# A change to a kernel

A Trainium2 kernel in Tile for eight cores. Each change is traced through the code before it is run; then its result is given, and at the end why.

## The reference

~~~python
import jax, jax.numpy as jnp
from jax import lax
import numpy as np
D_MODEL = 1024
BATCH = 1
SEQ = 1024
DEPTH = 1
CHUNK = 64
Q_BLOCK = 128
HEAD_DIM = 64
FOX_HEADS = 8
SB_HEADS = 8
FOX_WIDTH = FOX_HEADS * HEAD_DIM
SB_WIDTH = SB_HEADS * HEAD_DIM
MIX_WIDTH = FOX_WIDTH + SB_WIDTH
IN_SPLITS = (FOX_WIDTH, FOX_WIDTH, FOX_WIDTH, FOX_WIDTH, FOX_HEADS,
             SB_WIDTH, SB_WIDTH, SB_WIDTH, SB_WIDTH)
IN_WIDTH = 4 * FOX_WIDTH + FOX_HEADS + 4 * SB_WIDTH
DEEPNORM_ALPHA = (2.0 * DEPTH) ** 0.25
DEEPNORM_BETA = (8.0 * DEPTH) ** -0.25
LN_EPS = 1e-5
kernel_name = "hybrid_fox_stickbreaking_deepnorm_adaln"
def _layer_norm(x, gain=None, bias=None):
    xf = x.astype(jnp.float32)
    mu = jnp.mean(xf, axis=-1, keepdims=True)
    var = jnp.mean(jnp.square(xf - mu), axis=-1, keepdims=True)
    y = (xf - mu) * lax.rsqrt(var + LN_EPS)
    if gain is not None:
        y = y * gain.astype(jnp.float32) + bias.astype(jnp.float32)
    return y
def _split_columns(h):
    outs, off = [], 0
    for w in IN_SPLITS:
        outs.append(h[..., off:off + w])
        off += w
    return outs
def _to_heads(t, n_heads):
    b, s, _ = t.shape
    return t.reshape(b, s, n_heads, HEAD_DIM).transpose(0, 2, 1, 3)
def _from_heads(t):
    b, h, s, d = t.shape
    return t.transpose(0, 2, 1, 3).reshape(b, s, h * d)
def _fox_block(q, k, v, f_q, f_k, q_pos, k_pos):
    scale = HEAD_DIM ** -0.5
    s = jnp.einsum('bhqd,bhkd->bhqk', q, k).astype(jnp.float32) * scale
    s = s + (f_q[..., :, None] - f_k[..., None, :])
    causal = k_pos[None, :] <= q_pos[:, None]
    s = jnp.where(causal, s, -jnp.inf)
    p = jax.nn.softmax(s, axis=-1)
    return jnp.einsum('bhqk,bhkd->bhqd', p.astype(v.dtype), v)
def _stick_breaking_block(q, k, v, q_pos, k_pos):
    scale = HEAD_DIM ** -0.5
    z = jnp.einsum('bhqd,bhkd->bhqk', q, k).astype(jnp.float32) * scale
    strict = k_pos[None, :] < q_pos[:, None]
    log_beta = jax.nn.log_sigmoid(z)
    log_keep = jnp.where(strict, jax.nn.log_sigmoid(-z), 0.0)
    later = lax.cumsum(log_keep, axis=3, reverse=True) - log_keep
    w = jnp.where(strict, jnp.exp(log_beta + later), 0.0)
    return jnp.einsum('bhqk,bhkd->bhqd', w.astype(v.dtype), v)
def setup_float32(seed: int = 0) -> dict:
    key = jax.random.key(0)
    ks = jax.random.split(key, 16)
    x = jax.random.normal(ks[0], (BATCH, SEQ, D_MODEL), jnp.float32)
    c = jax.random.normal(ks[1], (BATCH, D_MODEL), jnp.float32)
    w_ada = jax.random.normal(ks[2], (DEPTH, D_MODEL, 3 * D_MODEL), jnp.float32) * (0.5 * D_MODEL ** -0.5)
    b_ada = 0.02 * jax.random.normal(ks[3], (DEPTH, 3 * D_MODEL), jnp.float32)
    col_scale = []
    for idx, w in enumerate(IN_SPLITS):
        is_value = idx in (2, 6)
        col_scale.append(jnp.full((w,), DEEPNORM_BETA if is_value else 1.0, jnp.float32))
    col_scale = jnp.concatenate(col_scale)
    w_in = jax.random.normal(ks[4], (DEPTH, D_MODEL, IN_WIDTH), jnp.float32) * (D_MODEL ** -0.5) * col_scale
    b_f = 2.0 + 0.5 * jax.random.normal(ks[5], (DEPTH, FOX_HEADS), jnp.float32)
    w_out = jax.random.normal(ks[6], (DEPTH, MIX_WIDTH, D_MODEL), jnp.float32) * (MIX_WIDTH ** -0.5) * DEEPNORM_BETA
    ln_g = 1.0 + 0.02 * jax.random.normal(ks[7], (DEPTH, D_MODEL), jnp.float32)
    ln_b = 0.02 * jax.random.normal(ks[8], (DEPTH, D_MODEL), jnp.float32)
    return {"x": x, "c": c, "w_ada": w_ada, "b_ada": b_ada, "w_in": w_in, "b_f": b_f,
            "w_out": w_out, "ln_g": ln_g, "ln_b": ln_b}
def reference_float32(x, c, w_ada, b_ada, w_in, b_f, w_out, ln_g, ln_b):
    dtype = x.dtype
    seq = x.shape[1]
    n_blocks = seq // Q_BLOCK
    pos = jnp.arange(seq, dtype=jnp.int32)
    for layer in range(DEPTH):
        mod = jax.nn.silu(c) @ w_ada[layer] + b_ada[layer]
        shift = mod[:, :D_MODEL]
        scale = mod[:, D_MODEL:2 * D_MODEL]
        gate = mod[:, 2 * D_MODEL:]
        u = (_layer_norm(x) * (1.0 + scale[:, None, :].astype(jnp.float32))
             + shift[:, None, :].astype(jnp.float32)).astype(dtype)
        h = u @ w_in[layer]
        fq, fk, fv, fg, ff, sq, sk, sv, sg = _split_columns(h)
        log_f = jax.nn.log_sigmoid(ff.astype(jnp.float32) + b_f[layer].astype(jnp.float32))
        f_cum = jnp.cumsum(log_f, axis=1).transpose(0, 2, 1)
        fq, fk, fv = _to_heads(fq, FOX_HEADS), _to_heads(fk, FOX_HEADS), _to_heads(fv, FOX_HEADS)
        sq, sk, sv = _to_heads(sq, SB_HEADS), _to_heads(sk, SB_HEADS), _to_heads(sv, SB_HEADS)
        fox_out, sb_out = [], []
        for i in range(n_blocks):
            qs, ke = i * Q_BLOCK, (i + 1) * Q_BLOCK
            q_pos, k_pos = pos[qs:ke], pos[:ke]
            fox_out.append(_fox_block(fq[:, :, qs:ke], fk[:, :, :ke], fv[:, :, :ke],
                                      f_cum[:, :, qs:ke], f_cum[:, :, :ke], q_pos, k_pos))
            sb_out.append(_stick_breaking_block(sq[:, :, qs:ke], sk[:, :, :ke], sv[:, :, :ke],
                                                q_pos, k_pos))
        y_fox = _from_heads(jnp.concatenate(fox_out, axis=2)) * jax.nn.silu(fg)
        y_sb = _from_heads(jnp.concatenate(sb_out, axis=2)) * jax.nn.silu(sg)
        y = jnp.concatenate([y_fox, y_sb], axis=-1) @ w_out[layer]
        resid = DEEPNORM_ALPHA * x.astype(jnp.float32) + gate[:, None, :].astype(jnp.float32) * y.astype(jnp.float32)
        x = _layer_norm(resid, ln_g[layer], ln_b[layer]).astype(dtype)
    return x
_drawn_inputs = setup_float32
def setup_float32(seed=0):
    import zlib
    import numpy as np
    out = dict(_drawn_inputs(seed))
    spreads = {}
    factors = {'b_ada': 8.0, 'b_f': 64.0, 'ln_g': 8.19, 'ln_b': 8.56}
    for name, (base, spread) in spreads.items():
        noise = np.random.default_rng([zlib.crc32(name.encode()), seed]).standard_normal(out[name].shape)
        drawn = base * np.exp(spread * noise) if base else spread * noise
        out[name] = __import__('jax').numpy.asarray(drawn.astype(out[name].dtype))
    for name, factor in factors.items():
        out[name] = (out[name] * factor).astype(out[name].dtype)
    return out
def setup_inputs():
    return {k: jnp.asarray(v).astype(jnp.bfloat16) for k, v in setup_float32(0).items()}
def reference(**inputs):
    out = reference_float32(**{k: v.astype(jnp.float32) for k, v in inputs.items()})
    return jax.tree.map(lambda v: v.astype(jnp.bfloat16), out)
~~~

## The kernel

This version passes the check below.

~~~python
import contextlib
from concourse import mybir
import concourse.bass as bass
from concourse import dve_ops
from concourse.libnrt import PhysicalAddress, get_dma_mask_from_physical, logical_to_physical_core_id
F32 = mybir.dt.float32
BF = mybir.dt.bfloat16
AF = mybir.ActivationFunctionType
ALU = mybir.AluOpType
ALPHA = 2.0 ** 0.25
EPS = 1e-5
NEG = -1e30
GROUPS = [list(range(8))]
PIECES = [(0, 512), (512, 768), (768, 1024)]
def input_shard_spec():
    cores = ("core_a", "core_b", "hbm")
    return {"c": (None, cores), "w_ada": (None, cores, None), "x": (None, cores, None)}
def kernel(tc, ins, outs):
    nc = tc.nc
    ET = mybir.EngineType
    with contextlib.ExitStack() as es:
        sb = es.enter_context(tc.sbuf_pool(name="sb", bufs=1))
        pa = es.enter_context(tc.psum_pool(name="pa", bufs=2))
        pb = es.enter_context(tc.psum_pool(name="pb", bufs=3))
        pc = es.enter_context(tc.psum_pool(name="pc", bufs=1))
        es.enter_context(tc.manual_schedule(engines={ET.PE, ET.Activation, ET.DVE, ET.SP, ET.Pool}))
        _body(tc, nc, ins, outs[0], sb, pa, pb, pc, es)
def _body(tc, nc, ins, out, sb, pa, pb, pc, es):
    x, c, w_ada, b_ada = ins["x"], ins["c"], ins["w_ada"], ins["b_ada"]
    w_in, b_f, w_out = ins["w_in"], ins["b_f"], ins["w_out"]
    ln_g, ln_b = ins["ln_g"], ins["ln_b"]
    V, A, G, PE, SP = nc.vector, nc.scalar, nc.gpsimd, nc.tensor, nc.sync
    def T(shape, dt, name):
        return sb.tile(shape, dt, name=name)
    def PA(name, dt=F32):
        return pa.tile([128, 2, 512], dt, name=name, tag="A")
    def PB(name, dt=F32):
        return pb.tile([128, 512], dt, name=name, tag="B")
    def PC(name, dt=F32):
        return pc.tile([128, 512], dt, name=name, tag="C")
    def after(ins_, on):
        tc.add_manual_dep(ins_.ins, on.ins.name,
                          mybir.DependencyInfo(mybir.DependencyClass.Sync, mybir.DependencyReason.DATA), reason="queue order")
    def mm(out_, lhsT, rhs, start, stop=True, skip=False, **kw):
        return PE.matmul(out_, lhsT=lhsT, rhs=rhs, start=start, stop=stop, skip_group_check=skip, **kw)
    ccol = T([128, 1], BF, "ccol")
    A.dma_start(out=ccol[:], in_=c[0:1, :].rearrange("o p -> p o"))
    xm = T([128, 1024], BF, "xm")
    for i in range(2):
        SP.dma_start(out=xm[:, i * 512:(i + 1) * 512], in_=x[0, :, i * 512:(i + 1) * 512])
    wa = T([128, 3072], BF, "wa")
    A.dma_start(out=wa[:, 1024:2048], in_=w_ada[0, :, 1024:2048])
    bada = T([24, 128], BF, "bada")
    A.dma_start(out=bada[:], in_=b_ada[0].rearrange("(t p) -> t p", p=128))
    W = T([128, 8, 513], BF, "W")
    goff = {0: (0, 2056), 1: (512, 2568), 2: (1536, 3592), 3: (1024, 3080)}
    def loadw(g, eng, id_):
        return [eng.dma_start(
            out=W[:, :, g * 128 + s * 64: g * 128 + (s + 1) * 64],
            in_=w_in[0, :, bass.ds(id_ * 64 + goff[g][s], 64)].rearrange("(t p) c -> p t c", p=128)) for s in range(2)]
    pid = SP.partition_id()
    loadw(3, SP, pid)
    SP.dma_start(out=W[:, :, 512:513], in_=w_in[0, :, bass.ds(pid + 2048, 1)].rearrange("(t p) c -> p t c", p=128))
    loadw(0, SP, pid)
    pieces = []
    for i, (a0, a1) in enumerate(PIECES):
        R = (a1 - a0) // 8
        nt = 128 // R
        pieces.append(dict(i=i, a0=a0, a1=a1, w=a1 - a0, h=a0 // 512, nj=a1 // 128, R=R, nt=nt, cw=1024 // nt,
                           Y=T([128, a1 - a0], BF, f"Y{i}"), ya=T([128, 8, R], BF, f"ya{i}"),
                           gat=T([128, 8, 1024 // nt], BF, f"gat{i}")))
    allcol = T([128, 8, 8], F32, "allcol")
    allsh = T([128, 8, 8], F32, "allsh")
    xd = nc.dram_tensor("xd", [8, 128, 1024], BF)
    allgate = T([128, 8, 8], F32, "allgate")
    uT = [T([128, 8, 2, 128], BF, f"uT{h}") for h in range(4)]
    gat2 = T([128, 8, 256], BF, "gatx")
    gat3 = T([128, 8, 512], BF, "gaty")
    gat4 = T([128, 8, 256], BF, "gatz")
    bufs = [allcol, allgate] + uT + [p["ya"] for p in pieces] + [p["gat"] for p in pieces] + [gat2, gat3, gat4, allsh, xd]
    SH, XD = len(bufs) - 2, len(bufs) - 1
    idb = T([128, 128], BF, "idb")
    G.memset(idb[:], 0.0)
    G.affine_select(idb[:], idb[:], pattern=[[-1, 128]], compare_op=ALU.not_equal, fill=1.0, base=0, channel_multiplier=1)
    mh = T([128, 1], F32, "mh")
    G.memset(mh[:], -0.5)
    cx = es.enter_context(tc.collective(replica_groups=GROUPS, shared_outs=[b_[:] for b_ in bufs], sems=len(bufs) + 1))
    def exchange(k, src, **pat):
        n_ = cx.remote_dma_broadcast_einops(bufs[k][:] if not 2 <= k < 6 else bufs[k][:].rearrange("p r t s -> p r (t s)"),
                                            src, remote_sem=cx.sems[k], **pat)
        return lambda: cx.wait_inc(cx.sems[k], n_, acquire=[bufs[k][:]])
    wrm = T([128, 512], BF, "wrm")
    V.memset(wrm[:], 0.0)
    qa = T([128, 1024], BF, "qa")
    ka = T([128, 1024], BF, "ka")
    qf = T([128, 1024], BF, "qf")
    kf = T([128, 1024], BF, "kf")
    qs = T([128, 1024], BF, "qs")
    ks = T([128, 1024], BF, "ks")
    VV = T([128, 8, 128], BF, "VV")
    for t_ in (ks[0:64, :], qf[64:128, :], kf[64:128, :]):
        V.memset(t_, 0.0)
    def warm(n, name):
        d_ = PA(name)[:, 0, :]
        for _ in range(n):
            mm(d_, wrm[:, 0:128], wrm[:], True)
    th = T([128, 1], F32, "th")
    cs = T([128, 1], BF, "cs")
    A.activation(th[:], ccol[:], AF.Tanh, scale=0.5)
    ones64 = T([128, 64], BF, "ones64")
    G.memset(ones64[:], 1.0)
    selS = T([128, 8, 32], BF, "selS")
    G.memset(selS[:], 1.0)
    G.affine_select(selS[:], selS[:], pattern=[[1, 8], [-1, 32]], compare_op=ALU.is_gt, fill=0.0, base=0, channel_multiplier=0)
    ML = T([128, 8, 128], BF, "ML")
    NL = T([128, 8, 128], BF, "NL")
    ctri = T([128, 128], F32, "ctri")
    onesf = T([128, 128], F32, "onesf")
    idf = T([128, 128], F32, "idf")
    selN = T([128, 128], BF, "selN")
    for t_, v_ in ((ML, 0.0), (NL, 0.0)):
        G.memset(t_[:].rearrange("p a b -> p (a b)").bitcast(F32), v_)
    for t_, v_ in ((ctri, 1.0), (onesf, 1.0), (idf, 0.0)):
        G.memset(t_[:], v_)
    G.memset(selN[64:96, :], 0.0)
    G.memset(selN[96:128, :], 1.0)
    st = T([128, 2, 6], F32, "st")
    mv = T([128, 2], F32, "mv")
    for i in range(2):
        V.bn_stats(st[:, i, :], xm[:, i * 512:(i + 1) * 512])
    V.scalar_tensor_tensor(cs[:], th[:], 1.0, ccol[:], op0=ALU.add, op1=ALU.mult)
    V.bn_aggr(mv[:], st[:].rearrange("p a b -> p (a b)"))
    ve1 = T([128, 1], F32, "ve1")
    rs1 = T([128, 1], F32, "rs1")
    V.tensor_scalar(ve1[:], mv[:, 1:2], EPS, None, op0=ALU.add)
    G.tensor_tensor(rs1[:], ve1[:], mh[:], op=ALU.pow)
    pm = PC("pm")
    for j in range(8, 16):
        mm(pm[:, j:j + 1], wa[:, j * 128:(j + 1) * 128], cs[:], j == 8, skip=True)
    warm(2, "warmt")
    nmr = T([128, 1], F32, "nmr")
    xn = T([128, 1024], BF, "xn")
    xnT = [T([128, 256], BF, f"xnT{h}") for h in range(4)]
    V.scalar_tensor_tensor(nmr[:], mv[:, 0:1], -1.0, rs1[:], op0=ALU.mult, op1=ALU.mult)
    A.activation(xn[:, 512:1024], xm[:, 512:1024], AF.Identity, bias=nmr[:, 0:1], scale=rs1[:, 0:1])
    V.tensor_scalar(xn[:, 0:256], xm[:, 0:256], mv[:, 0:1], rs1[:, 0:1], op0=ALU.subtract, op1=ALU.mult)
    colS, colH, colG = (T([128, 8], F32, f"col{k}") for k in range(3))
    colop = V.tensor_scalar(colS[:], pm[:, 8:16], 0.5, None, op0=ALU.mult)
    V.tensor_scalar(xn[:, 256:512], xm[:, 256:512], mv[:, 0:1], rs1[:, 0:1], op0=ALU.subtract, op1=ALU.mult)
    rcv_col = exchange(0, colS[:], repeat="R p f -> S p R f")
    rcv_u = []
    for h in range(4):
        tp = PB(f"tp{h}", BF)
        for t in range(2):
            PE.transpose(tp[:, t * 128:(t + 1) * 128], xn[:, (h * 2 + t) * 128:(h * 2 + t + 1) * 128], idb[:])
        ev = V.tensor_copy(xnT[h][:], tp[:, 0:256])
        rcv_u.append(exchange(2 + h, xnT[h][:], repeat="R p f -> S p R f"))
        if h == 0:
            after(SP.dma_start(out=wa[:, 0:1024], in_=w_ada[0, :, 0:1024]), ev)
    tpc = PC("tpc", BF)
    PE.transpose(tpc[:, 0:24], bada[:], idb[0:24, 0:24])
    bT = T([128, 24], F32, "bT")
    V.tensor_copy(bT[:], tpc[:, 0:24])
    def xrows():
        xf = xd.rearrange("r p c -> (r p) c")
        for p in pieces:
            R, cw = p["R"], p["cw"]
            for e in range(p["nt"]):
                SP.dma_start(out=p["xr"][e * R:(e + 1) * R, :], in_=xf[bass.ds(pid * R + p["a0"], R), e * cw:(e + 1) * cw])
    rcv_col()
    for r_ in rcv_u:
        r_()
    msum = T([128, 16], F32, "msum")
    V.tensor_reduce(msum[:, 8:16], allcol[:].rearrange("p r j -> p j r"), axis=mybir.AxisListType.X, op=ALU.add)
    sc1 = T([128, 8], F32, "sc1")
    V.scalar_tensor_tensor(sc1[:], msum[:, 8:16], 1.0, bT[:, 8:16], op0=ALU.add, op1=ALU.add)
    shT = T([128, 8], BF, "shT")
    Wm = T([128, 8, 513], BF, "Wm")
    def scalew(lo, hi, ts=range(8)):
        return [V.tensor_scalar(Wm[:, t, lo:hi], W[:, t, lo:hi], sc1[:, t:t + 1], None, op0=ALU.mult) for t in ts]
    bias = T([128, 3], F32, "bias")
    def biasof(gk):
        bp = PC(f"bp{gk}")
        for t in range(8):
            mm(bp[:, 0:1], W[:, t, gk * 128:(gk + 1) * 128], shT[:, t:t + 1], t == 0, t == 7)
        V.tensor_copy(bias[:, gk:gk + 1], bp[:, 0:1])
    warm(5, "warm1")
    scalew(384, 513)
    scq = scalew(0, 128)
    for ins_ in loadw(1, SP, pid):
        after(ins_, scq[4])
    bfc = T([128, 1], BF, "bfc")
    SP.dma_start(out=bfc[:], in_=b_f[0:1, bass.ds(pid, 1)].to_broadcast([128, 1]))
    marks = {}
    wo = T([128, 8, 1024], BF, "wo")
    lng, lnb = {}, {}
    for p in pieces:
        i, R, nt, cw = p["i"], p["R"], p["nt"], p["cw"]
        p["xr"] = T([128, cw], BF, f"xr{i}")
        if R not in lng:
            lng[R] = T([128, cw], BF, f"lng{R}")
            lnb[R] = T([128, cw], BF, f"lnb{R}")
    wv = w_out[0].rearrange("(s r d) c -> s d r c", s=2, d=64)
    def late():
        after(SP.dma_start(out=wa[:, 2048:3072], in_=w_ada[0, :, 2048:3072]), marks["colH"])
        loadw(2, SP, pid)
        SP.dma_start(out=wo[0:64, :, :], in_=wv[0])
    def later():
        after(SP.dma_start(out=wo[64:128, :, :], in_=wv[1]), marks["colG"])
        for R in lng:
            nt, cw = 128 // R, 1024 * R // 128
            for e in range(nt):
                SP.dma_start(out=lng[R][e * R:(e + 1) * R, :], in_=ln_g[0:1, e * cw:(e + 1) * cw].to_broadcast([R, cw]))
                SP.dma_start(out=lnb[R][e * R:(e + 1) * R, :], in_=ln_b[0:1, e * cw:(e + 1) * cw].to_broadcast([R, cw]))
    def shift():
        V.tensor_reduce(msum[:, 0:8], allsh[:].rearrange("p r j -> p j r"), axis=mybir.AxisListType.X, op=ALU.add)
        V.tensor_tensor(shT[:], msum[:, 0:8], bT[:, 0:8], op=ALU.add)
    vb = T([128, 129], F32, "vb")
    qs8 = T([128, 1], F32, "qs8")
    def biases():
        bp = PC("bp")
        for t in range(8):
            mm(bp[:, 0:129], shT[:, t:t + 1].to_broadcast([128, 128]), W[:, t, 384:513], t == 0, skip=True)
        for t in range(8):
            mm(bp[:, 132:133], W[:, t, 0:128], shT[:, t:t + 1], False, skip=True)
        V.tensor_copy(vb[:], bp[:, 0:129])
        V.tensor_copy(bias[:, 0:1], bp[:, 132:133])
        V.tensor_scalar(qs8[:], bias[:, 0:1], 0.125, None, op0=ALU.mult)
    mF = T([128, 128], BF, "mF")
    mS = T([128, 128], BF, "mS")
    idn = T([128, 128], BF, "idn")
    hA = T([128, 128], BF, "hA")
    hB = T([128, 128], BF, "hB")
    ntri = T([128, 128], BF, "ntri")
    pairM = {R: T([128, 128], F32, f"pairM{R}") for R in lng}
    pairN = {R: T([128, 128], F32, f"pairN{R}") for R in lng}
    epc = {R: T([128, 1], F32, f"epc{R}") for R in lng}
    V.memset(qs[0:64, :], 0.0)
    for R, m_ in epc.items():
        V.memset(m_[:], EPS / (ALPHA * ALPHA) * 1024 * R / 128)
    zer = T([128, 8], F32, "zer")
    V.memset(zer[:], 0.0)
    nlx = T([128, 8], F32, "nlx")
    V.memset(nlx[:, 0:1], 0.0)
    V.memset(ML[:, :, 98:101], -1.0)
    V.memset(NL[:, :, 96:98], 1.0)
    for t_, v_ in [(idn, 0.0), (hA, 0.0), (hB, 0.0), (mF, 0.0), (mS, 0.0), (ntri, -1.0)] + [(m_, 0.0) for m_ in pairM.values()]:
        V.memset(t_[:], v_)
    ks8 = ks[0:32, :].rearrange("p (b k) -> p b k", b=8)
    G.affine_select(ks8, ks8, pattern=[[-1, 8], [0, 128]], compare_op=ALU.not_equal, fill=-1.0, base=0, channel_multiplier=1)
    G.affine_select(ctri[:], ctri[:], pattern=[[1, 128]], compare_op=ALU.is_ge, fill=0.0, base=0, channel_multiplier=-1)
    G.affine_select(idn[:], idn[:], pattern=[[-1, 128]], compare_op=ALU.not_equal, fill=-1.0, base=0, channel_multiplier=1)
    G.affine_select(selN[96:128, :], selN[96:128, :], pattern=[[0, 128]], compare_op=ALU.is_ge, fill=0.0, base=-2, channel_multiplier=1)
    G.affine_select(selN[96:128, :], selN[96:128, :], pattern=[[0, 128]], compare_op=ALU.is_ge, fill=0.0, base=4, channel_multiplier=-1)
    tpre = T([128, 1], F32, "tpre")
    A.activation(tpre[:], mh[:], AF.Softplus)
    BIG, SM, HU = 1e25, 1e-10, 1e12
    pm2 = PC("pm2")
    def shiftcol():
        for j in range(8):
            mm(pm2[:, j:j + 1], wa[:, j * 128:(j + 1) * 128], cs[:], j == 0, skip=True)
        marks["colH"] = V.tensor_scalar(colH[:], pm2[:, 0:8], 0.5, None, op0=ALU.mult)
        return exchange(SH, colH[:], repeat="R p f -> S p R f")
    def put(t_, base, cm, fill, op=ALU.not_equal, step=1):
        G.affine_select(t_, t_, pattern=[[step, 128]], compare_op=op, fill=fill, base=base, channel_multiplier=cm)
    put(hA[0:64, :], 0, -2, BIG)
    put(hA[0:64, :], -1, -2, 1.0)
    put(hB[0:64, :], 1, 2, -HU, ALU.is_ge, -1)
    put(hB[0:64, :], -1, -2, -SM)
    put(hA[64:128, :], 0, -2, 1.0)
    put(hA[64:128, :], -1, -2, BIG)
    put(hB[64:128, :], -1, -2, -HU, ALU.is_ge, 1)
    put(hB[64:128, :], -1, -2, -SM)
    vp = [PB(f"vp{b}") for b in range(3)]
    def vmm(ts):
        for sti in range(8):
            b, i = divmod(sti, 3)
            for t in ts:
                mm(vp[b][:, i * 129:(i + 1) * 129], uT[t // 2][:, sti, t % 2, :], Wm[:, t, 384:513], t == 0 and i == 0, skip=True)
    QK0 = PA("qk0")
    def qk0(ts):
        for t in ts:
            for h in range(2):
                mm(QK0[:, h, :], Wm[:, t, 0:128], uT[t // 2][:, 4 * h:4 * h + 4, t % 2, :], t == 0, t == 7)
    def scaleact(lo, hi, ts):
        for t in ts:
            A.activation(Wm[:, t, lo:hi], W[:, t, lo:hi], AF.Identity, scale=sc1[:, t:t + 1])
    negb = T([128, 1], F32, "negb")
    for tq in range(4):
        vmm(range(2 * tq, 2 * tq + 2))
        if tq == 2:
            shiftcol()()
            late()
        qk0(range(2 * tq, 2 * tq + 2))
    scalew(128, 256, range(4))
    scaleact(128, 256, range(4, 8))
    shift()
    biases()
    V.scalar_tensor_tensor(negb[:], bfc[:], -1.0, vb[:, 128:129], op0=ALU.mult, op1=ALU.subtract)
    nlf = T([128, 8], F32, "nlf")
    for b in range(3):
        n = 3 if b < 2 else 2
        v3 = vp[b][:, 0:n * 129].rearrange("p (a b) -> p a b", b=129)
        A.activation(nlf[:, b * 3:b * 3 + n], v3[:, :, 128], AF.Softplus, bias=negb[:], scale=-1.0)
    def vadd(b):
        n = 3 if b < 2 else 2
        v3 = vp[b][:, 0:n * 129].rearrange("p (a b) -> p a b", b=129)
        V.tensor_tensor(VV[:, b * 3:b * 3 + n, :], v3[:, :, 0:128],
                        vb[:, 0:128].rearrange("p (o c) -> p o c", o=1).to_broadcast([128, n, 128]), op=ALU.add)
    V.tensor_tensor_scan(nlx[:, 1:8], nlf[:, 0:7], zer[:, 0:7], 0.0, op0=ALU.add, op1=ALU.add)
    vadd(0)
    vadd(1)
    vadd(2)
    k0 = PA("k0")
    kt = {0: k0[:, 0, :]}
    def kmm(h, ts):
        if h not in kt:
            kt[h] = PC("k1")[:]
        for t in ts:
            mm(kt[h], Wm[:, t, 128:256], uT[t // 2][:, 4 * h:4 * h + 4, t % 2, :], t == 0, t == 7)
    G.affine_select(mF[:], mF[:], pattern=[[1, 128]], compare_op=ALU.is_ge, fill=NEG, base=0, channel_multiplier=-1)
    G.affine_select(mS[:], mS[:], pattern=[[1, 128]], compare_op=ALU.is_gt, fill=NEG, base=0, channel_multiplier=-1)
    G.affine_select(ntri[:], ntri[:], pattern=[[-1, 128]], compare_op=ALU.is_ge, fill=0.0, base=0, channel_multiplier=1)
    G.affine_select(idf[:], idf[:], pattern=[[-1, 128]], compare_op=ALU.not_equal, fill=1.0, base=0, channel_multiplier=1)
    idr = T([128, 128], mybir.dt.float32r, "idr")
    G.tensor_copy(idr[:], idf[:])
    def nfrow(h):
        np_ = PB(f"nr{h}")
        for b in range(4):
            mm(np_[:, b * 128:(b + 1) * 128], NL[:, 4 * h + b, :], idb[:], True)
        (A.copy if h == 0 else V.tensor_copy)(kf[96:101, h * 512:(h + 1) * 512], np_[96:101, :])
    nfb = T([128, 1024], F32, "nfb")
    def nfbc(h):
        nbp = PB(f"nbp{h}")
        mm(nbp[:], selN[64:128, :], kf[64:128, h * 512:(h + 1) * 512], True)
        A.copy(nfb[:, h * 512:(h + 1) * 512], nbp[:])
    kmm(0, range(8))
    A.activation(qa[:, 512:1024], QK0[:, 1, :], AF.Identity, bias=qs8[:, 0:1], scale=0.125)
    A.activation(qa[:, 0:512], QK0[:, 0, :], AF.Identity, bias=qs8[:, 0:1], scale=0.125)
    ms = k0[:, 1, :]
    for gk in (1, 2):
        for t in range(8):
            mm(ms[:, gk - 1:gk], W[:, t, gk * 128:(gk + 1) * 128], shT[:, t:t + 1], gk == 1 and t == 0, skip=True)
    for j in range(8):
        mm(ms[:, 2 + j:3 + j], wa[:, (16 + j) * 128:(17 + j) * 128], cs[:], False, skip=True)
    marks["colG"] = V.tensor_scalar(colG[:], ms[:, 2:10], 0.5, None, op0=ALU.mult)
    V.tensor_copy(bias[:, 1:3], ms[:, 0:2])
    A.activation(ka[:, 0:512], kt[0], AF.Identity, bias=bias[:, 1:2])
    rcv_gate = exchange(1, colG[:], repeat="R p f -> S p R f")
    later()
    G.tensor_copy(qf[0:64, :], qa[0:64, :])
    G.tensor_copy(qs[64:128, :], qa[64:128, :])
    nfp = PB("nfp")[:, 0:8]
    mm(nfp, ctri[:], nlf[:], True, False)
    mm(nfp, onesf[:], nlx[:], False, True)
    r1 = T([128, 8], F32, "nr1")
    r2 = T([128, 8], F32, "nr2")
    V.tensor_copy(NL[:, :, 98], nfp)
    V.tensor_tensor(r1[:], nfp, NL[:, :, 98], op=ALU.subtract)
    V.tensor_copy(NL[:, :, 99], r1[:])
    V.tensor_tensor(r2[:], r1[:], NL[:, :, 99], op=ALU.subtract)
    V.tensor_copy(NL[:, :, 100], r2[:])
    kmm(1, range(0, 4))
    scalew(256, 384, range(4))
    nfrow(0)
    nfrow(1)
    kmm(1, range(4, 8))
    V.tensor_scalar(ka[:, 512:1024], kt[1], bias[:, 1:2], None, op0=ALU.add)
    gsum = T([128, 8], F32, "gsum")
    gT = T([128, 8], BF, "gT")
    gall = T([128, 1024], BF, "gall")
    wg = T([128, 8, 4, 258], BF, "wg")
    wsum = T([128, 8], F32, "wsum")
    def gatev():
        rcv_gate()
        V.tensor_reduce(gsum[:], allgate[:].rearrange("p r j -> p j r"), axis=mybir.AxisListType.X, op=ALU.add)
        V.tensor_tensor(gsum[:], gsum[:], bT[:, 16:24], op=ALU.add)
        V.tensor_scalar(gT[:], gsum[:], 0.5 / ALPHA, None, op0=ALU.mult)
    def gateall():
        gtp = PA("gtp")
        for r in range(8):
            mm(gtp[:, r // 4, (r % 4) * 128:(r % 4 + 1) * 128], gT[:, r:r + 1].to_broadcast([128, 128]), idb[:], True)
        A.copy(gall[:], gtp[:].rearrange("p a b -> p (a b)"))
        for t_ in [p["gat"] for p in pieces] + [gat2, gat3, gat4]:
            G.memset(t_[:].rearrange("p r c -> p (r c)").bitcast(F32), 0.0)
        for R, m_ in pairM.items():
            nt = 128 // R
            for k in range(-(nt - 1), nt):
                G.affine_select(m_[:], m_[:], pattern=[[-1, 128]], compare_op=ALU.not_equal, fill=1.0 / 1024, base=k * R, channel_multiplier=1)
            G.tensor_scalar(pairN[R][:], m_[:], -1.0, None, op0=ALU.mult)
    def wgv(rs_):
        for r in rs_:
            V.custom_op(dve_ops.TENSOR_TENSOR_REDUCE, out=wg[:, r, :, 0:256], in0=wo[:, r, :].rearrange("p (e c) -> p e c", e=4),
                        in1=gall[:].rearrange("p (e c) -> p e c", e=4), s0=0.0, s1=1.0, accum_out=wsum[:, r:r + 1])
    def wgp(r):
        G.tensor_tensor(wg[:, r, :, 0:256], wo[:, r, :].rearrange("p (e c) -> p e c", e=4),
                        gall[:].rearrange("p (e c) -> p e c", e=4), op=ALU.mult)
    def wga(r):
        wj = T([128, 4, 256], BF, f"wj{r}")
        A.activation(wj[:], wg[:, r, :, 0:256], AF.Identity, accum_out=wsum[:, r:r + 1])
    def wgm():
        V.tensor_scalar(wg[:, :, :, 256], wsum[:].rearrange("p (r o) -> p r o", o=1).to_broadcast([128, 8, 4]), -1.0 / 1024, None, op0=ALU.mult)
    def xsums(*ps):
        for p in ps:
            p["xs"] = T([128, 1], F32, f"xs{p['i']}")
            xj = T([128, p["cw"]], BF, f"xj{p['i']}")
            A.activation(xj[:], p["xr"][:], AF.Identity, accum_out=p["xs"][:])
    gb = [T([128, 512], F32, f"gb{h}") for h in range(2)]
    gs = [T([128, 512], F32, f"gs{h}") for h in range(2)]
    gp = {}
    def gmm(h, ts):
        if ts[0] == 0:
            gp[h] = PC(f"gp{h}")
        for t in ts:
            mm(gp[h][:], Wm[:, t, 256:384], uT[t // 2][:, 4 * h:4 * h + 4, t % 2, :], t == 0, t == 7)
        if ts[-1] == 7:
            if h == 0:
                A.activation(gb[h][:], gp[h][:], AF.Identity, bias=bias[:, 2:3])
            else:
                V.tensor_scalar(gb[h][:], gp[h][:], bias[:, 2:3], None, op0=ALU.add)
    L = {}
    mcol = T([128, 8, 2], F32, "mcol")
    junk = [T([128, 512], BF, f"junk{i}") for i in range(2)]
    def first(*two):
        zt = PA(f"z1_{two[0][2]}_{two[0][3]}")
        act = []
        for n_, (i, kc, h, j) in enumerate(two):
            n1 = min(512, (i + 1) * 128 - kc * 512)
            q0, q1 = max(j * 128, h * 512), (h + 1) * 512
            n2 = q1 - q0
            sp = PB(f"s1_{i}_{kc}")
            zp = zt[:, n_, :]
            mm(sp[:, 0:n1], qa[0:64, i * 128:(i + 1) * 128], ka[0:64, kc * 512:kc * 512 + n1], True)
            mm(zp[:, 0:n2], ka[64:128, j * 128:(j + 1) * 128], qa[64:128, q0:q1], True)
            if kc * 512 + n1 == (i + 1) * 128:
                mm(sp[:, n1 - 128:n1], hA[0:64, :], hB[0:64, :], False, skip=True)
            if q0 == j * 128:
                mm(zp[:, 0:128], hA[64:128, :], hB[64:128, :], False, skip=True)
            s0 = -3.0e38 if kc == 0 else mcol[:, i, 0:1]
            V.custom_op(dve_ops.TENSOR_TENSOR_REDUCE_ADD_MAX, out=junk[kc][:, 0:n1], in0=sp[:, 0:n1], in1=nfb[:, kc * 512:kc * 512 + n1],
                        s0=s0, s1=1.0, accum_out=mcol[:, i, kc:kc + 1])
            act.append((h, j, n2, zp))
        for h, j, n2, zp in act:
            L[(h, j)] = T([128, n2], BF, f"L_{h}_{j}")
            A.activation(L[(h, j)][:], zp[:, 0:n2], AF.Softplus)
    def msplit(h):
        m = mcol[:, 4 * h:4 * h + 4, h]
        r1_ = T([128, 4], F32, f"r1_{h}")
        mlv = ML[:, 4 * h:4 * h + 4, :]
        V.tensor_copy(mlv[:, :, 96], m)
        V.tensor_tensor(r1_[:], m, mlv[:, :, 96], op=ALU.subtract)
        V.tensor_copy(mlv[:, :, 97], r1_[:])
    def mrow(h, eng=A.copy):
        mp = PB(f"mp{h}")
        for b in range(4):
            mm(mp[:, b * 128:(b + 1) * 128], ML[:, 4 * h + b, :], idn[:], True)
        eng(qf[96:101, h * 512:(h + 1) * 512], mp[96:101, :])
    def suffix(h, eng=A.copy):
        sp = PB(f"suf{h}")
        js = list(range(0 if h == 0 else 1, 4 * h + 4))
        started = set()
        for j in js:
            lo = max(j * 128 - h * 512, 0)
            for e in range(2):
                l2 = max(lo, e * 256)
                if l2 < (e + 1) * 256:
                    mm(sp[e * 64:e * 64 + 32, l2 - e * 256:256], selS[:, j, :], L[(h, j)][:, l2 - lo:(e + 1) * 256 - lo],
                       e not in started, skip=True, tile_position=(0, e * 64))
                    started.add(e)
        for e in range(2):
            eng(qs[0:8, h * 512 + e * 256:h * 512 + (e + 1) * 256], sp[e * 64:e * 64 + 8, 0:256])
    p0 = [(0, 0, 0, 3), (1, 0, 0, 2), (2, 0, 0, 1), (3, 0, 0, 0)]
    p1 = [(4, 0, 1, 0), (4, 1, 1, 7), (5, 0, 1, 1), (5, 1, 1, 6), (6, 0, 1, 2), (6, 1, 1, 5), (7, 0, 1, 3), (7, 1, 1, 4)]
    nfbc(0)
    first(p0[0], p0[1])
    nfbc(1)
    scalew(256, 384, range(4, 8))
    gatev()
    G.tensor_copy(kf[0:64, :], ka[0:64, :])
    G.tensor_copy(ks[64:128, :], ka[64:128, :])
    exchange(XD, xm[:], repeat="R p f -> S R p f")()
    xrows()
    gmm(0, range(0, 4))
    first(p0[2], p0[3])
    msplit(0)
    gmm(0, range(4, 8))
    first(p1[0], p1[1])
    gateall()
    first(p1[2], p1[3])
    wgv(range(0, 1))
    suffix(0)
    first(p1[4], p1[5])
    mrow(0)
    gmm(1, range(0, 4))
    first(p1[6], p1[7])
    msplit(1)
    def scores(p, j):
        i, h = p["i"], p["h"]
        q0, q1 = max(j * 128, p["a0"]), p["a1"]
        n = q1 - q0
        diag = q0 == j * 128
        if j == 0:
            p["ofs"] = PB(f"ofs{i}")
            p["shared"] = p is pieces[1]
            p["rs"] = p["ofs"][:, 256:512] if p["shared"] else PB(f"rs{i}")[:, :]
        sp = PA(f"se_{i}_{j}")
        lo = q0 - max(j * 128, h * 512)
        mm(sp[:, 0, 0:n], kf[:, j * 128:(j + 1) * 128], qf[:, q0:q1], True)
        mm(sp[:, 1, 0:n], ks[:, j * 128:(j + 1) * 128], qs[:, q0:q1], True)
        mm(sp[:, 1, 0:n], ntri[:], L[(h, j)][:, lo:lo + n], False, skip=True)
        if diag and p is pieces[-1]:
            mm(sp[:, 0, 0:128], idb[:], mF[:], False, skip=True)
            mm(sp[:, 1, 0:128], idb[:], mS[:], False, skip=True)
        Pw = T([128, 2, n], BF, f"Pw_{i}_{j}")
        A.activation(Pw[:], sp[:, :, 0:n], AF.Exp)
        if diag and p is not pieces[-1]:
            G.affine_select(Pw[:, :, 0:128], Pw[:, :, 0:128], pattern=[[-1, 2], [1, 128]], compare_op=ALU.is_ge, fill=0.0,
                            base=0, channel_multiplier=-1)
        p[j] = Pw
    def pv(p, j, part):
        Pw = p[j]
        lo, wd = max(j * 128, p["a0"]) - p["a0"], p["w"]
        ofs, rs = p["ofs"], p["rs"]
        if part == 0:
            for b in range(lo // 128, wd // 128):
                mm(rs[:, b:b + 1], Pw[:, 0, b * 128 - lo:(b + 1) * 128 - lo], ones64[:, 0:1], not p.get("rsopen"), skip=True)
                p["rsopen"] = True
            return
        st_ = j == 0 and not p["shared"]
        mm(ofs[0:64, lo:wd], VV[:, j, 0:64], Pw[:, 0, :], st_, skip=True)
        mm(ofs[64:128, lo:wd], VV[:, j, 64:128], Pw[:, 1, :], st_, skip=True)
    def fin1(p):
        i, nb = p["i"], p["w"] // 128
        rc = p["rc"] = T([128, nb], mybir.dt.float32r if p is pieces[-1] else F32, f"rc{i}")
        hl = p["rhl"] = T([128, 2, nb], BF, f"rhl{i}")
        with nc.allow_low_precision(reason="the second part carries the rest"):
            V.reciprocal(rc[:], p["rs"][:, 0:nb])
            if p is pieces[-1]:
                return
            V.reciprocal(hl[:, 0, :], p["rs"][:, 0:nb])
        V.tensor_tensor(hl[:, 1, :], rc[:], hl[:, 0, :], op=ALU.subtract)
    def fin2(p):
        i, wd, h = p["i"], p["w"], p["h"]
        rb = p["rs"]
        for b in range(wd // 128):
            ob = rb[0:64, b * 128:(b + 1) * 128]
            if p is pieces[-1]:
                mm(ob, p["rc"][:, b:b + 1].to_broadcast([128, 64]), idr[:], True)
                continue
            for z in range(2):
                mm(ob, p["rhl"][:, z, b:b + 1].to_broadcast([128, 64]), idb[:], z == 0, z == 1)
        if p["shared"]:
            return
        fin3(p)
    def fin3(p):
        i, wd, h, rb = p["i"], p["w"], p["h"], p["rs"]
        go = p["a0"] - h * 512
        gg = gs[h]
        if p is pieces[-1]:
            V.tensor_tensor(p["Y"][:], p["ofs"][:, 0:wd], gg[:, go:go + wd], op=ALU.mult)
            p["last"] = V.tensor_tensor(p["Y"][0:64, :], rb[0:64, 0:wd], p["Y"][0:64, :], op=ALU.mult)
        else:
            V.tensor_tensor(gg[0:64, go:go + wd], rb[0:64, 0:wd], gg[0:64, go:go + wd], op=ALU.mult)
            V.tensor_tensor(p["Y"][:], p["ofs"][:, 0:wd], gg[:, go:go + wd], op=ALU.mult)
        exchange(6 + i, p["Y"][:].rearrange("p (s f) -> p s f", s=8), rearrange="R P S F -> S P R F")()
    def outproj(p, mid=None):
        i, R, nt, cw = p["i"], p["R"], p["nt"], p["cw"]
        op = p["op"] = PB(f"op{i}") if p is pieces[-1] else PC(f"op{i}")
        pl = pieces[-1]
        vt = p["vt"] = pl["rs"][:, 500:503] if p is pieces[0] else PA(f"vt{i}")[:, 0, 0:3]
        tiles = [(slice(e * R, (e + 1) * R), dict(skip=True, tile_position=(0, e * R))) for e in range(nt)]
        wide = cw == 512
        mn = p["mn"] = vt[:, 1:2] if wide else op[:, 256:257]
        for rows, kw in tiles:
            mm(op[rows, 0:cw], idb[:, rows], p["xr"][:], True, **kw)
        def small():
            fresh = p is not pieces[0] or not pl.get("rsopen")
            if p is pieces[0]:
                pl["rsopen"] = True
            for rows, kw in tiles:
                mm(vt[rows, 0:1], pairM[R][:, rows], epc[R][:], fresh, **kw)
                mm(mn[rows, 0:1], pairN[R][:, rows], p["xs"][:], False, **kw)
        if not wide:
            small()
        for n_, r in enumerate((0, 1, 2, 3, 4, 5, 7, 6)):
            if n_ == 4 and mid is not None:
                mid()
            for e, (rows, kw) in enumerate(tiles):
                if wide:
                    mm(op[rows, 0:512], p["ya"][:, r, :], wg[:, r, 2 * e:2 * e + 2, 0:256], False, **kw)
                else:
                    mm(op[rows, 0:257], p["ya"][:, r, :], wg[:, r, e, 0:257], False, **kw)
        p["small"] = small
    def outmean(p):
        R, nt, mn = p["R"], p["nt"], p["mn"]
        p["small"]()
        if p is pieces[0]:
            for r in range(8):
                for e in range(nt):
                    mm(mn[e * R:(e + 1) * R, :], p["ya"][:, r, :], wg[:, r, 0, 256:257], False, skip=True, tile_position=(0, e * R))
    def ln2a(p):
        ln2n(p)
        ln2q(p)
    def ln2n(p):
        i = p["i"]
        nm = p["nm"] = T([128, 1], F32, f"nm{i}")
        (V.tensor_copy if p is pieces[0] else A.copy)(nm[:], p["mn"])
    def ln2q(p):
        i, cw, op, nm = p["i"], p["cw"], p["op"], p["nm"]
        sq = T([128, cw], F32, f"sq{i}")
        s2 = p["s2"] = T([128, 1], F32, f"sxx{i}")
        A.activation(sq[:], op[:, 0:cw], AF.Square, bias=nm[:, 0:1], accum_out=s2[:])
    def ln2t(p):
        t1 = p["t1"] = T([128, p["cw"]], F32, f"t1{p['i']}")
        V.scalar_tensor_tensor(t1[:], p["op"][:, 0:p["cw"]], p["nm"][:, 0:1], lng[p["R"]][:], op0=ALU.add, op1=ALU.mult)
    def ln2v(p):
        R = p["R"]
        for e in range(p["nt"]):
            rows = slice(e * R, (e + 1) * R)
            mm(p["vt"][rows, 0:1], pairM[R][:, rows], p["s2"][:], False, skip=True, tile_position=(0, e * R))
    def ln2r(p):
        i, vt = p["i"], p["vt"]
        rs2 = p["rs2"] = T([128, 1], F32, f"rs2{i}")
        va = T([128, 1], F32, f"va{i}")
        if p is pieces[0]:
            V.tensor_copy(va[:], vt[:, 0:1])
            G.tensor_tensor(rs2[:], va[:], mh[:], op=ALU.pow)
        else:
            A.activation(va[:], vt[:, 0:1], AF.Sqrt)
            V.reciprocal(rs2[:], va[:])
    def ln2b(p):
        i, R, cw = p["i"], p["R"], p["cw"]
        res = p["res"] = T([128, cw], BF, f"res{i}")
        V.scalar_tensor_tensor(res[:], p["t1"][:], p["rs2"][:, 0:1], lnb[R][:], op0=ALU.mult, op1=ALU.add)
    def own(p):
        for k_, t_, rows, _ in p["parts"]:
            V.tensor_copy(bufs[k_][rows, 0, :], p["res"][rows, :])
    def store(p, dep=None):
        R, nt = p["R"], p["nt"]
        ov = out[0, p["a0"]:p["a1"], :].rearrange("(r w) (e c) -> e w r c", r=8, e=nt)
        for e in range(nt):
            src = p["parts"][-1][1] if e >= nt // 2 else p["gat"]
            d_ = SP.dma_start(out=ov[e], in_=src[e * R:(e + 1) * R, :, :])
            if dep is not None:
                after(d_, dep)
    def stores():
        with tc.If(pid == 0):
            store(pieces[0], pieces[-1]["last"])
            store(pieces[1])
            store(pieces[2])
    def gather(p, when=0):
        parts = [x_ for x_ in p["parts"] if x_[3] == when]
        kept, res = p is not pieces[0], p["res"]
        for arm in tc.SwitchCoreId([mybir.EngineType.Pool], n=128):
            rank = arm.logical % 8
            phys = [logical_to_physical_core_id(arm.logical - rank + r, arm.node_id_4, trn_type="TRN2") for r in range(8)]
            mine = bin(get_dma_mask_from_physical(arm.pa.phys, phys[0])).count("1")
            for k_, t_, rows, _ in parts if rank or not kept else []:
                cx.remote_dma(bufs[k_][rows, rank, :], res[rows, :], remote_sem=cx.sems[k_], local_sem=cx.sems[len(bufs)],
                              pid=PhysicalAddress.from_phys(phys[0]).pnc, routing_id=arm.pa.rid,
                              dma_engine_mask=get_dma_mask_from_physical(arm.pa.phys, phys[0]))
            if rank == 0:
                n_ = sum(bin(get_dma_mask_from_physical(q, phys[0])).count("1") for q in phys[kept:])
                for k_, t_, rows, _ in parts:
                    cx.wait_inc(cx.sems[k_], n_, acquire=[bufs[k_][:]])
            if p is pieces[-1]:
                cx.wait_inc(cx.sems[len(bufs)], mine * sum(len(q["parts"]) for q in (pieces if rank else pieces[:1])), block_collective=True)
    def tanhs(h):
        tg = T([128, 512], F32, f"tg{h}")
        A.activation(tg[:], gb[h][:], AF.Tanh, scale=0.5)
        V.scalar_tensor_tensor(gs[h][:], tg[:], 1.0, gb[h][:], op0=ALU.add, op1=ALU.mult)
    lo_, hi_ = slice(0, 64), slice(64, 128)
    pA, pB, pC = pieces
    pA["parts"] = [(9, pA["gat"], lo_, 0), (13, gat3, hi_, 0)]
    pB["parts"] = [(10, pB["gat"], lo_, 0), (14, gat4, hi_, 0)]
    pC["parts"] = [(11, pC["gat"], lo_, 0), (12, gat2, hi_, 0)]
    units = [(p, j) for p in pieces for j in range(p["nj"])]
    todo, pre = {}, {}
    def at(idx, f, *a_):
        todo.setdefault(idx, []).append((f, a_))
    at(0, gmm, 1, range(4, 8))
    at(0, wgv, range(1, 2))
    at(1, mrow, 1, V.tensor_copy)
    at(1, suffix, 1, V.tensor_copy)
    at(2, tanhs, 0)
    at(2, wgv, range(2, 3))
    at(3, wgp, 7)
    at(5, wgv, range(3, 4))
    at(8, wgv, range(4, 5))
    at(9, wgv, range(5, 6))
    at(11, wga, 7)
    at(12, xsums, pA)
    at(12, wgv, range(6, 7))
    at(12, wgm)
    at(12, tanhs, 1)
    at(12, xsums, pB, pC)
    idx = 0
    while idx < len(units) + 2 or any(k >= idx for k in todo):
        if idx < len(units):
            scores(*units[idx])
        if idx % 2 == 1:
            us = [u for u in (idx - 3, idx - 2) if 0 <= u < len(units)]
            for f, a_ in pre.pop(idx, []):
                f(*a_)
            for u in us:
                pv(*units[u], 0)
                if units[u][1] == units[u][0]["nj"] - 1 and not units[u][0]["shared"]:
                    fin1(units[u][0])
            for u in us:
                if 0 <= u < len(units):
                    p, j = units[u]
                    pv(p, j, 1)
                    if j == p["nj"] - 1:
                        if p["shared"]:
                            fin1(p)
                        tail = p is pieces[-1]
                        if not p["shared"]:
                            at(idx if tail else idx + 2, fin2, p)
                        if tail:
                            sqw = T([128, 1], F32, "sqw")
                            A.activation(sqw[:], mh[:], AF.Sqrt, scale=-1.0)
                            at(idx, outproj, pB)
                            at(idx, ln2a, pB)
                            at(idx, ln2t, pB)
                            at(idx, outproj, pC, lambda: ln2v(pB))
                            at(idx, ln2r, pB)
                            at(idx, ln2a, pC)
                            at(idx, ln2b, pB)
                            at(idx, ln2t, pC)
                            at(idx, ln2v, pC)
                            at(idx, ln2r, pC)
                            at(idx, own, pB)
                            at(idx, gather, pB)
                            at(idx, ln2b, pC)
                            at(idx, own, pC)
                            at(idx, gather, pC)
                            at(idx, stores)
                        elif p is pieces[0]:
                            at(idx + 7, outproj, p, lambda: fin2(pieces[1]))
                            at(idx + 7, outmean, p)
                            at(idx + 7, ln2n, p)
                            at(idx + 7, fin3, pieces[1])
                            at(idx + 8, ln2q, p)
                            pre[idx + 10] = [(ln2v, (p,))]
                            at(idx + 10, ln2r, p)
                            at(idx + 10, ln2t, p)
                            at(idx + 10, ln2b, p)
                            at(idx + 10, gather, p)
        for f, a_ in todo.pop(idx, []):
            f(*a_)
        idx += 1
~~~

## The check

Each version is built for the chip and then run in the instruction-level simulator with its race detector on. The run must end, and the outputs must be finite and agree with the reference within bounds. A version can fail by a data race, a semaphore race, a deadlock, NaN or inf, wrong values, a read of memory that it has not written, or a refusal by the build. The simulator fills memory that was never written with NaN and refuses most reads of bytes that still belong to an earlier tile. Tile gives a tile its slot at its first write; tiles of one tag take their slots in the order in which the code first writes them, while other ready work may be reordered; a deadlock over slots is found when the kernel is built.

## Change 1, to the kernel above

~~~diff
--- before.py
+++ after.py
@@ -694,12 +694,13 @@
     at(12, wgm)
     at(12, tanhs, 1)
     at(12, xsums, pB, pC)
+    batches = {5: (0, 1, 2, 3), 8: (4, 5, 6), 11: (7, 8, 9), 14: (10, 11, 12), 17: (13, 14, 15), 19: (16, 17)}
     idx = 0
     while idx < len(units) + 2 or any(k >= idx for k in todo):
         if idx < len(units):
             scores(*units[idx])
-        if idx % 2 == 1:
-            us = [u for u in (idx - 3, idx - 2) if 0 <= u < len(units)]
+        if idx in batches:
+            us = batches[idx]
             for f, a_ in pre.pop(idx, []):
                 f(*a_)
             for u in us:
~~~

### Trace

1. Hunk, line by line.
 - `batches = {5: (0, 1, 2, 3), 8: (4, 5, 6), 11: (7, 8, 9), 14: (10, 11, 12), 17: (13, 14, 15), 19: (16, 17)}` is a new Python table.
 - `if idx in batches: us = batches[idx]` replaces `if idx % 2 == 1` with its pair (idx-3, idx-2). It moves `pv` calls (PSUM `ofs`, `rs`, tag B) and the trips on which `pre.pop(idx, [])` runs; `fin1` and the scheduling through `at` stand under the same condition. No new tile, semaphore or shape.

2. Coverage of units. `nj` is 4, 6, 8, so there are 18 units: pA 0–3, pB 4–9, pC 10–17. The old trips were 3:(0,1), 5:(2,3), 7:(4,5), 9:(6,7), 11:(8,9), 13:(10,11), 15:(12,13), 17:(14,15), 19:(16,17). The new table names 0 to 17 once each, in order. The newest unit in a batch is idx-2 (5→3, 8→6, 11→9, 14→12, 17→15, 19→17), so `p[j] = Pw` exists at each read. The loop bound `len(units) + 2` = 20 reaches 19.

3. Could a `Pw` be overwritten while it is held longer? Each name `Pw_{i}_{j}` is distinct in the bufs=1 pool, so a late reader keeps its own slot. The `se_` score tiles are released by the Exp, not by `pv`.

4. Tag B, three slots. pA's `rs0` and `ofs0` are now first written at idx 5 instead of 3; `mp1` and `suf1` are written at idx 1 before either. `fin2(pA)` still sits at 5+2 = 7 and calls `fin3(pA)`. `ofs1` is first written at 8, after that. `rs2` is first written at 12 by `outmean`'s `small()`, `ofs2` at 14, and `op2` after `fin3(pB)` at 12 has read `ofs1`. At most three are needed together, and the PE order holds no wait on later PE work. No slot cycle shows.

5. PSUM flags. At idx 5 part 0 runs for units 0–3: the first `rs` matmul has start, and `rsopen` stops later ones. `fin1(pA)` follows u=3, then part 1 starts at j=0 with `st_` true. For shared pB, the first `rs` matmul at idx 8 opens the bank; the `ofs` writes have start false, and those of j=0 find their bits clear, so they overwrite, as the Trainium skill's PSUM page states for flags 0. `fin1(pB)` is still at 11 and `fin2(pB)` inside `outproj` at 12. For pC, `small()` at 12 sets `pl["rsopen"]` before `pv(pC, 0, 0)` at 14, so column 500 keeps its value and columns 0, 1 overwrite clear bits. These sums survive the regrouping.

6. The keyed callbacks. Unit 3 ends pA at idx 5 in both versions. There `pre[idx + 10] = [(ln2v, (p,))]` stores under key 15, and `at(idx + 10, ln2r, p)`, `ln2t`, `ln2b`, `gather` also go to 15. Is `pre` drained at 15? The drain `for f, a_ in pre.pop(idx, [])` stands inside `if idx in batches`, whose keys are 5, 8, 11, 14, 17, 19. Fifteen is missing. Under the old test 15 was odd, so it was drained. `todo.pop(idx, [])` runs on every idx, so `ln2r` and its followers still run. `ln2v(pA)` is never emitted.

7. Consequence. `ln2v` adds `pairM` times `p["s2"]` to `vt[rows, 0:1]`. Without it `vt` column 0 holds only the term from `small()`: `pairM` × `epc`. With R=64, nt=2, each row sums two entries: 2 × (1/1024) × (1e-5/1.414 × 512) = 7.07e-6. This was written with start, so nothing unwritten is read. `ln2r` computes `va` to the power -0.5, about 376, whereas the true factor comes from the variance of a residual of order one. `ln2b` forms `t1 * rs2 + lnb`, so rows 0–511 are normalised hundreds of times too large, yet positive variance keeps them finite.

8. Does the gap also break ordering? `ln2q` still writes `s2`, which now has no reader; `ln2r` reads `vt` after the `small()` matmuls through tracked dependencies. `gather(pA)` and its semaphore counts are unchanged, since `parts` and the call order pB, pC follow as before. pB and pC call `ln2v` through `at` and as `mid` at 19, so their variances are intact.

9. Weighing. Units, slots, flags and semaphores come out sound; the one certain fault is the dropped variance matmul for piece 0. It involves no wait and no unwritten byte, so the run should end with finite outputs, with half the rows scaled far off. Wrong values are the forecast.

Verdict before the run: it gives wrong values (chance of passing: 3 in 100).

### Result

The version gave wrong values.

~~~text
AssertionError: relative error 2.657201e+02 > 2e-2
assert 265.7201294591365 < 0.02
~~~

## Trying a fix

Steps 6 and 7 found it: key 15 of `pre` is never drained, so `ln2v(pA)` is missing and `rs2` is about 376. The relative error 265.72 against 2e-2 fits half the rows at that scale. The drain must run at every `idx`, before any batch's `pv`.

~~~diff
--- before.py
+++ after.py
@@ -700,8 +700,8 @@
         if idx < len(units):
             scores(*units[idx])
+        for f, a_ in pre.pop(idx, []):
+            f(*a_)
         if idx in batches:
             us = batches[idx]
-            for f, a_ in pre.pop(idx, []):
-                f(*a_)
             for u in us:
                 pv(*units[u], 0)
~~~

At 15 `ln2v(pA)` now comes after `ln2q` at 13 has written `s2` and before `ln2r` reads `vt`. Its matmuls add at column 500 of `rs2`, whose bits `small()` set at 12; the batch at 14 touches only columns 0 to 3, without start. No tile or slot is added. The remaining risk is a rounding or ordering fault of the regrouped `pv` calls that the large error hid, which looks small. Chance of passing: 93 in 100.

The patched version passed the check.

The pass confirms that the missing drain at 15 was the fault and that the regrouped `pv` calls pass this check; the patched version was not run on a chip. The patch cures the fault and gives up no batch.

"must run at every `idx`" is false: `pre` only ever holds key 15, so `15: ()` in `batches` would also do. "columns 0 to 3" is false: pC is 256 wide, so columns 0 and 1.

## Why change 1 failed

The rule that decides the case is in the code: work put in `pre` is emitted only on a trip that pops its key, and the key is the `idx` of the trip that ends pA plus ten, here 15. The old odd-trip test included that trip, which protected the passing kernel. A chip would get the same wrong numbers, since the matmuls are absent from the program (not run).

The trace in hindsight. Step 6 decided it, by setting the deferred key against the keys of the new table, and step 7's arithmetic recounts. The result is in line with steps 2 to 5: no slot deadlock, unwritten read or race was reported, and the patched version keeps the same batches and passes, so the regrouping itself is sound under this check. Step 8's finding that pB and pC keep their variance fits an error of about 376 × √½ rather than 376, if the error is a norm over all rows.

To carry over. When a loop's trip condition is changed, list the keys of every deferred table that is drained inside that condition and check each against the new set of trips, not only the work that the table of trips names.
